# A change to a kernel

A Trainium2 kernel in raw Bass. Each change is traced through the code before it is run; then its result is given, and at the end why.

## The inputs

From the reference program:

~~~python
D_MODEL = 1024
BATCH = 1
SEQ = 512
DEPTH = 1
CHUNK = 64
Q_BLOCK = 128
DA_HEADS = 4
DA_HEAD_DIM = 64
DA_WIDTH = DA_HEADS * 2 * DA_HEAD_DIM
SB_HEADS = 8
SB_HEAD_DIM = 64
SB_WIDTH = SB_HEADS * SB_HEAD_DIM
MIX_WIDTH = DA_WIDTH + SB_WIDTH
IN_WIDTH = 3 * DA_WIDTH + 3 * SB_WIDTH
REL_BUCKETS = 32
REL_MAX_DIST = 128
N_GROUPS = 4
EXPERTS_PER_GROUP = 8
N_EXPERTS = N_GROUPS * EXPERTS_PER_GROUP
TOP_K = 2
EXPERT_HIDDEN = 512
MOE_BLOCK = 256
EPS = 1e-6
CTX_LEN = 256
GRID_W = 64
FOURIER_GROUPS = 4
FOURIER_GROUP_DIM = 128
FOURIER_WIDTH = FOURIER_GROUPS * FOURIER_GROUP_DIM
MLA_HEADS = 8
QK_NOPE_DIM = 64
QK_ROPE_DIM = 32
V_HEAD_DIM = 64
Q_LORA_RANK = 256
KV_LORA_RANK = 128
MIX_WIDTH_2 = FOURIER_WIDTH + MLA_HEADS * V_HEAD_DIM
KV_COL = FOURIER_WIDTH + Q_LORA_RANK
IN_WIDTH_2 = FOURIER_WIDTH + Q_LORA_RANK + KV_LORA_RANK + QK_ROPE_DIM
D_FF = -(-8 * D_MODEL // (3 * 256)) * 256
ROPE_BASE = 10000.0
NORM_EPS = 1e-6
_drawn_inputs = setup_inputs
def setup_inputs(seed=0):
    out = dict(first_inputs(seed))
    for name, value in second_inputs(seed + 1).items():
        if name != "x":
            out[name + "_2"] = value
    return out
def setup_inputs(seed=0):
    import zlib
    import numpy as np
    out = dict(_drawn_inputs(seed))
    spreads = {}
    factors = {'qn_g': 2.677,
     'kn_g': 3.153,
     'lam_q1': 62.068,
     'sb_out_g': 2.824,
     'b_router_g': 53.608,
     'b_router_e': 6.544,
     'ctx_2': 3.155,
     'g_q_a_2': 8.0,
     'g_kv_a_2': 2.978,
     'lam_k2': 2.77,
     'subln_g': 4.071,
     'g_ffn': 2.86,
     'b_ada_2': 3.83,
     'g_post_mix_2': 4.877,
     'g_pre_ffn_2': 3.261,
     'g_post_ffn_2': 4.54}
    for name, (base, spread) in spreads.items():
        noise = np.random.default_rng([zlib.crc32(name.encode()), seed]).standard_normal(out[name].shape)
        drawn = base * np.exp(spread * noise) if base else spread * noise
        out[name] = __import__('jax').numpy.asarray(drawn.astype(out[name].dtype))
    for name, factor in factors.items():
        out[name] = (out[name] * factor).astype(out[name].dtype)
    return out
~~~

## The kernel

This version passes the check below. Parts that the changes do not touch are left out, as marked.

~~~python
from contextlib import ExitStack
import numpy as np
import concourse.bass as bass
from concourse import mybir
F32 = mybir.dt.float32
F32R = mybir.dt.float32r
SBUF_BYTES = 229376
I32 = mybir.dt.int32
ALU = mybir.AluOpType
ACT = mybir.ActivationFunctionType
AX = mybir.AxisListType.X
EPS = 1e-6
# ... lines 13 to 20 left out
N_PARAM = 927
C_ID, C_BLK, C_ONE, C_NTRI, C_NONE, C_STRI, C_REV, C_IOTA, C_IE, C_THR, C_PERM, C_I99, C_THH, C_FOLD, C_END = (
    0, 128, 256, 384, 512, 640, 768, 896, 1024, 1056, 1064, 1192, 1200, 1208, 1272)
class Steps:
    def __init__(self, e, sem):
        self.e, self.sem, self.n = e, sem, 0
    def __call__(self, ins):
        self.n += 1
        ins.then_inc(self.sem, 1)
        self.e.wait_ge(self.sem, self.n)
# ... lines 31 to 36 left out
def mm(e, o, l, r, first, last):
    return e.matmul(o, l, r, start=first, stop=last, skip_group_check=True)
def acc(e, o, pairs):
    for k, (l, r) in enumerate(pairs):
# ... lines 41 to 46 left out
def program(nc, I, out):
    ctx = ExitStack()
    with ctx:
        body(nc, ctx, I, out)
def body(nc, ctx, I, out):
    base, end = {}, [-(-(SBUF_BYTES - nc.sbuf_bytes_remaining) // 32) * 32]
    def sb(name, shape, dt=F32):
# ... lines 54 to 56 left out
        return nc.alloc_sbuf_tensor_at(name, shape, dt, offset=base[name])
    def again(name, shape, on, at=0):
        return nc.alloc_sbuf_tensor_at(name, shape, F32R, offset=base[on] + 4 * at)
    def sem(name):
        return ctx.enter_context(nc.semaphore(name))
    ring = sb("ring", [128, NSLOT, SLOT])
    X = sb("X", [128, 4, 1024])
# ... lines 64 to 67 left out
    TMP = sb("TMP", [128, 4096])
    CST = sb("CST", [128, C_END])
    PRM = sb("PRM", [128, N_PARAM + 320])
# ... lines 71 to 75 left out
    P = [ps[:, b, :] for b in range(8)]
# ... lines 77 to 81 left out
    ntri = CST[:, C_NTRI:C_NTRI + 128]
    none = CST[:, C_NONE:C_NONE + 128]
    stri = CST[:, C_STRI:C_STRI + 128]
    rev = CST[:, C_REV:C_REV + 128]
    iota = CST[:, C_IOTA:C_IOTA + 128]
    iexp = CST[:, C_IE:C_IE + 32]
    thr, thh = CST[:, C_THR:C_THR + 7], CST[:, C_THH:C_THH + 7]
    i99 = CST[:, C_I99:C_I99 + 8]
    perm = CST[:, C_PERM:C_PERM + 128]
    fold, fold_t = (CST[:, C_FOLD + 32 * k:C_FOLD + 32 * k + 32] for k in range(2))
    at = [0]
    def prm(n):
        at[0] += n
        assert at[0] <= N_PARAM + 320
        return PRM[:, at[0] - n:at[0]]
    g_attn, g_ffn, g_pre, g_pref, g_post, g_postf = (prm(8) for _ in range(6))
    qg, kg, sbg, slg, kvg = (prm(1) for _ in range(5))
    qag = prm(2)
    bada = prm(48)
    cc = prm(16).rearrange("p (k r) -> p k r", r=2)
    lam = prm(256)
    brt = prm(36)
    WR = prm(512).rearrange("p (c n) -> p c n", c=8)
    RB = prm(4)[0:32, :]
    assert at[0] == N_PARAM
    MOD = prm(96).rearrange("p (k r) -> p k r", r=2)
    Am = prm(16).rearrange("p (k r) -> p k r", r=2)
    Af = prm(8)
    GPm, GPf = prm(8), prm(8)
    ss, rs = prm(4), prm(4)
    sso, rso = prm(16), prm(16)
    nlam = prm(1)
    lt = prm(4)
    mx, nm, zz, rz = (prm(6) for _ in range(4))
    gate = prm(8).rearrange("p (j t) -> p j t", j=2)
    S = prm(8).rearrange("p (j t) -> p j t", j=2)
    small = prm(64)
# ... lines 119 to 125 stand in the diff
    dq, dk, sq, sk = (B3[:, 2048 * m:2048 * m + 2048].rearrange("p (m n) -> p m n", m=4) for m in range(4))
    dv = B1[:, 0:2048].rearrange("p (t n) -> p t n", t=4)
    sv = B1[:, 2048:4096].rearrange("p (t n) -> p t n", t=4)
    ZERO = ring[0:64, 4, 0:1024]
    UH, UL = ([again(f"{n}{k}", [128, 1024], "ring", SLOT * 3 + 2048 * k + a) for k in range(2)] for n, a in (("UH", 0), ("UL", 1024)))
    NORM = [ring[:, 0, 1280:1792], LW[:, 0:512]]
    PROJ = (3, 4, 5, 2, 0, 1)
    TB = TO[:, 0:2048].rearrange("p (h n) -> p h n", h=4)
    SSQ = B2[:, 3584:4096]
    OD = TO[:, 2048:4096].rearrange("p (t n) -> p t n", t=4)
    CS = MISC[:, 0:256].rearrange("p (k r) -> p k r", r=32)
    lj, jk = MISC[:, 256:320], MISC[:, 320:448]
    ce = small[:, 0:16].rearrange("p (k r) -> p k r", r=2)
    AD = [B2[:, 2048 + 512 * g:2560 + 512 * g] for g in range(3)]
    E = [[TMP[:, 1024 * k + 512 * j:1024 * k + 512 * j + 512] for j in range(2)] for k in range(3)]
    WT = [TMP[:, 3072 + 512 * k:3584 + 512 * k] for k in range(2)]
    DA = [(qt, h) for qt in (3, 2, 1, 0) for h in range(4)]
    oT = B3[:, 4096:6144].rearrange("p (m n) -> p m n", m=4)
    LP = [TMP[:, 1280 * k:1280 * k + 1280] for k in range(2)]
    AE = [TMP[:, 2560:3840], ring[:, 4, 2560:3840], ring[:, 0, 0:1280]]
    LH = [again(f"LH{k}", [128, 1280], "ring", SLOT * 4 + 1280 * k) for k in range(2)]
    LL = [again(f"LL{k}", [128, 1280], "TMP", 1280 * k) for k in range(2)]
    TRI = again("TRI", [128, 256], "TMP", 3840)
    ntr, nor = TRI[:, 0:128], TRI[:, 128:256]
    off = [0, 512, 896, 1152]
    grp = [(0, 512), (512, 896), (896, 1280)]
    split = [(0, 512), (512, 896), (896, 1152)]
    blocks = [[0], [1], [2, 3]]
    odv = TO[:, 2048:4096].rearrange("p (g n) -> p g n", n=128)
    OHD, OLD = again("OHD", [128, 4, 512], "B23"), again("OLD", [128, 4, 512], "B1", 2048)
    OHS, OLS = again("OHS", [128, 4, 512], "B23", 4096 + 6144), again("OLS", [128, 4, 512], "B23", 4096 + 4096)
    WO = [(0, 2), (0, 3), (0, 0), (0, 1), (1, 0), (1, 1), (1, 2), (1, 3)]
    WO_BANKS = [[0, 1, 2, 3], [6, 7, 4, 5]]
    h2T = B3[:, 0:4096].rearrange("p (c n) -> p c n", c=8)
    LT = TMP[:, 3584:4096]
    OH = [B2[:, 512 * k:512 * k + 512].rearrange("p (t n) -> p t n", t=4) for k in range(2)]
    OHX = B2[:, 1024:1536].rearrange("p (t n) -> p t n", t=4)
    XT = [B2[:, 1536 + 1024 * k:2560 + 1024 * k].rearrange("p (c n) -> p c n", c=8) for k in range(2)]
    SL = TMP[0:64, 0:512]
    HG = [TMP[0:64, 512 + 512 * k:1024 + 512 * k] for k in range(2)]
    HT = [TMP[:, 1536 + 256 * k:1792 + 256 * k].rearrange("p (f n) -> p f n", f=4) for k in range(2)]
    YS = [TMP[:, 2048 + 512 * k:2560 + 512 * k] for k in range(2)]
# ... lines 168 to 172 left out
    def tmp(*shape):
        n = int(np.prod(shape))
        w = TMP[:, dat[0]:dat[0] + n]
# ... lines 176 to 189 left out
    OX = [TMP[:, 256 * j:256 * j + 256].rearrange("p (t n) -> p t n", t=4) for j in range(2)]
    XX = TMP[:, 512:1024].rearrange("p (c n) -> p c n", c=8)
    SX, HX, YX = TMP[0:64, 1024:1536], TMP[0:64, 1536:2048], TMP[:, 2304:2816]
    TX = TMP[:, 2048:2304].rearrange("p (f n) -> p f n", f=4)
# ... lines 194 to 198 left out
    jc = TMP[:, 0:1024]
    hT = B1[:, :].rearrange("p (c n) -> p c n", c=8)
    DR = [B2[:, 128 * k:128 * k + 128] for k in range(4)]
    FT = B3[:, 0:1281]
# ... lines 203 to 208 left out
    RC, RSn = TMP[:, 3072:3584], TMP[:, 3584:4096]
    qa = TO[:, 0:1024].rearrange("p (m n) -> p m n", m=2)
    QSQ, qden = [TMP[:, 0:512], TMP[:, 512:1024]], TMP[:, 0:512]
# ... lines 212 to 217 left out
    KSQ, KDEN = TMP[:, 1024:1536], TMP[:, 1536:2048]
    xr, ur = TMP[:, 0:512], TMP[:, 512:1024]
    gpm = TO[:, 0:1024]
    gpf = TMP[:, 3072:4096]
    DG = [B2[:, 2048 + 512 * n:2560 + 512 * n] for n in range(4)]
    UT = [TMP[:, 0:512], TMP[:, 2048:2560]]
    UO = [TMP[:, 2560:2816], TMP[:, 2816:3072]]
    AG, FS = [TMP[:, 512:1024], TMP[:, 1024:1536]], TMP[:, 1536:2048]
    AM = [B3[0:1, 1408:1536], B3[0:1, 1536:1664]]
    PT = [B[:, 0:3072].rearrange("p (k n) -> p k n", k=6) for B in (B1, B3)]
    E2 = [TMP[:, 768 * k:768 * k + 768] for k in range(3)]
    sc = 96.0 ** -0.5
    yt = TMP[:, 1024:2048]
    XH, XL = (again(n, [128, 8, 512], "ring", SLOT * k) for n, k in (("XH", 3), ("XL", 4)))
    WH = [again(f"WH{k}", [128, 2048], o, 0) for k, o in enumerate(("B1", "TO"))]
    WL = [again(f"WL{k}", [128, 2048], o, 2048) for k, o in enumerate(("B1", "TO"))]
    xn3 = B3[:, 4096:8192].rearrange("p (t n) -> p t n", t=4)
    HF = [TMP[:, 2048 + 256 * k:2304 + 256 * k] for k in range(4)]
    aT = B23[:, 0:11264].rearrange("p (f n) -> p f n", f=22)
    SG = [TMP[:, 2048 + 512 * k:2560 + 512 * k] for k in range(2)]
    items = [I["w_in"][m] for m in PROJ]
    I_ADA = len(items)
    items += [I["w_ada_2"][b] for b in range(12)]
    I_WO = len(items)
    items += [I["w_o"][h] for h in range(2)]
    I_EXP = len(items)
    for x in range(NE):
        items += [I["w1"][x], I["w3"][x], I["w2"][x]]
    I_IN2 = len(items)
    items += [I["w_in_2"][:, 0:3328], I["w_b_2"], I["w_in_2"][:, 3328:7424]]
    I_OUT = len(items)
    items += [I["w_out_2"][h] for h in range(2)]
    I_GU = len(items)
    items += [I["w_gu_2"][b] for b in range(11)]
    I_DN = len(items)
    items += [I["w_down_2"][:, 4096 * b:min(4096 * b + 4096, 22528)] for b in range(6)]
    where, before, landed = [], [], []
    line_up, count = [0, 1, 2], [0] * (NSLOT + 3)
    for i in range(len(items)):
        line_up = {I_EXP + 1: [4], I_EXP + 4: [3], I_EXP + 5: [NSLOT + 2, NSLOT + 1, NSLOT]}.get(i, []) + line_up
        if i == I_ADA:
            line_up = [1, 2, 0]
        if i == I_IN2:
            line_up = [k for k in line_up if k < 3]
        if i == I_EXP + 57:
            line_up.remove(NSLOT + 2)
        k = line_up.pop(0)
        line_up.append(k)
        before.append(max([j for j in range(i) if where[j] == k], default=None))
        where.append(k)
        count[k] += 16
        landed.append(count[k])
    last_in_TO = max(j for j in range(len(items)) if where[j] == NSLOT + 2)
    def slot_at(i, lo, hi):
        k = where[i]
        return ring[:, k, lo:hi] if k < NSLOT else (B3[:, 0:4096], B3[:, 4096:8192], TO)[k - NSLOT][:, lo:hi]
    def slot(i, n, cols, at=0):
        return slot_at(i, at, at + n * cols).rearrange("p (c n) -> p c n", c=n)
    i1, iw, i0 = I_IN2, I_IN2 + 1, I_IN2 + 2
    W1, W0 = slot(i1, 8, 416), slot(i0, 8, 512)
    WQ = slot(iw, 2, 768)
    WKV = slot_at(iw, 1536, 2560)
    WF, FC = slot_at(iw, 2560, 3072), slot_at(iw, 3072, 3328)
    wv = WKV[:, 512:1024]
    WO2 = [slot(I_OUT + h, 8, 512) for h in range(2)]
    slot_in = [sem(f"slot{k}_in") for k in range(NSLOT + 3)]
# ... lines 284 to 289 stand in the diff
        sem(n) for n in ("xT_mm", "hT_hi", "hT_lo", "proj_hi", "proj_lo", "proj_mm"))
    dn_act, dn_mm, dqk_out, dv_out, sq_out, sk_out, sv_out = (
        sem(n) for n in ("dn_act", "dn_mm", "dqk_out", "dv_out", "sq_out", "sk_out", "sv_out"))
    tb_set, lam_dot, lam_exp, lam_set, cs_exp, cs_set = (
        sem(n) for n in ("tb_set", "lam_dot", "lam_exp", "lam_set", "cs_exp", "cs_set"))
    da_s, da_max, da_exp, da_w, da_T, da_wt, da_o, od_out = (
        sem(n) for n in ("da_s", "da_max", "da_exp", "da_w", "da_T", "da_wt", "da_o", "od_out"))
    ada_mm, ada_row, ada_T, ada_mod, mod_set = (sem(n) for n in ("ada_mm", "ada_row", "ada_T", "ada_mod", "mod_set"))
    tri_set, sb_z, sb_log, sb_relu, sb_lsel, sb_split, sb_s, sb_exp, sb_asel, sb_o, sb_oT = (
        sem(n) for n in ("tri_set", "sb_z", "sb_log", "sb_relu", "sb_lsel", "sb_split", "sb_s", "sb_exp", "sb_asel", "sb_o", "sb_oT"))
    sbn_act, sbn_mm, sbn_out, od_sq, od_rs, od_nrm, od_T, od_hi, od_lo, so_hi, so_lo = (
        sem(n) for n in ("sbn_act", "sbn_mm", "sbn_out", "od_sq", "od_rs", "od_nrm", "od_T", "od_hi", "od_lo", "so_hi", "so_lo"))
    wo_hi, wo_lo, wo_mm, x1 = (sem(n) for n in ("wo_hi", "wo_lo", "wo_mm", "x1"))
    h2_sq, h2_rs, h2_T, h2c_act, h2c_dve, h2n, lg_mm, lg_cp, lg_T, rt_step, ms_set, rank_mm, s0_set = (
        sem(n) for n in ("h2_sq", "h2_rs", "h2_T", "h2c_act", "h2c_dve", "h2n", "lg_mm", "lg_cp", "lg_T", "rt_step", "ms_set", "rank_mm", "s0_set"))
    eg_sub, e2_sub, eg_exp, gate_set, si_set = (sem(n) for n in ("eg_sub", "e2_sub", "eg_exp", "gate_set", "si_set"))
    oh_set, ga_mm, ga_xt, up_mm, up_sl, up_hg, hg_T, ht_cp, dn_mm2, ys_cp = (
        sem(n) for n in ("oh_set", "ga_mm", "ga_xt", "up_mm", "up_sl", "up_hg", "hg_T", "ht_cp", "down_mm", "ys_cp"))
    y_out = [sem("y0_out"), sem("y1_out")]
    cleared = sem("cleared")
    ctx_in, cr_act, cr_dve, cT_mm, cT_dve = (sem(n) for n in ("ctx_in", "cr_act", "cr_dve", "cT_mm", "cT_dve"))
# ... lines 311 to 317 stand in the diff
                    sb_asel, sb_oT, sbn_act, sbn_mm, sbn_out, od_sq, od_rs, od_nrm, od_T, od_hi, od_lo, so_hi, so_lo, wo_hi, x1,
                    sb_o, wo_lo, wo_mm, h2_sq, h2_rs, h2_T, h2c_act, h2c_dve, lg_mm, lg_cp, lg_T]
    again_ = iter(spent)
    gb_in = [next(again_) for n in range(8)]
    ft_in, rope_in, out_done = (next(again_) for n in ("ft_in", "rope_in", "out_done"))
    xo, xo_act, xo_T, hT_dve, hT_act = (next(again_) for n in ("xo", "xo_act", "xo_T", "hT_dve", "hT_act"))
    qa_mm, qa_act, qa_dve, qn_mm, kv_mm, kr_act, kvn_act, kvn_mm, kvn_dve = (
        next(again_) for n in ("qa_mm", "qa_act", "qa_dve", "qn_mm", "kv_mm", "kr_act", "kvn_act", "kvn_mm", "kvn_dve"))
    qr_mm, q_dve, q_act, kr_mm, kr_dve, pos_mm, pos_act, pos_dve, tu_mm, tu_dve = (
        next(again_) for n in ("qr_mm", "q_dve", "q_act", "kr_mm", "kr_dve", "pos_mm", "pos_act", "pos_dve", "tu_mm", "tu_dve"))
    v_mm, v_act, k_mm, k_dve, k_act, kr_pool = (next(again_) for n in ("v_mm", "v_act", "k_mm", "k_dve", "k_act", "kr_pool"))
    dg_set, sp_mm, sp_cp, cw_mm, cw_cp, fi_mm, fi_cp, eo_set, fc_mm, fc_cp, ft_mm, ft_cp, fo_cp = (
        next(again_) for n in ("dg_set", "sp_mm", "sp_cp", "cw_mm", "cw_cp", "fi_mm", "fi_cp", "eo_set", "fc_mm", "fc_cp", "ft_mm", "ft_cp", "fo_cp"))
    ml_s, ml_max, ml_e, ml_n, ml_T, ml_pt, ml_o, ml_cat = (
        next(again_) for n in ("ml_s", "ml_max", "ml_e", "ml_n", "ml_T", "ml_pt", "ml_o", "ml_cat"))
    wout_mm, gm_act, gm_dve, x3_act, x3n = (next(again_) for n in ("wout_mm", "gm_act", "gm_dve", "x3_act", "x3n"))
    h3_T, h3_act, h3_dve, h3_hi, h3_lo = (next(again_) for n in ("h3_T", "h3_act", "h3_dve", "h3_hi", "h3_lo"))
    ws_hi, ws_lo, gu_mm, sg_act, at_dve, as_hi, as_lo, down_mm, gf_act, gf_dve = (
        next(again_) for n in ("ws_hi", "ws_lo", "gu_mm", "sg_act", "at_dve", "as_hi", "as_lo", "ffn_down_mm", "gf_act", "gf_dve"))
    def consumed(j):
        if j < I_ADA:
            return proj_lo, 4 * j + 4
        if j < I_WO:
            return ada_mm, j - I_ADA + 1
        if j < I_EXP:
            return wo_lo, 4 * (j - I_WO) + 4
        if j < I_IN2:
            return (dn_mm2 if (j - I_EXP) % 3 == 2 else up_mm), (j - I_EXP) // 3 + 1
        if j < I_OUT:
            return (kv_mm, 2) if j == i1 else (k_mm, 4) if j == iw else (fi_mm, 4)
        if j < I_GU:
            return wout_mm, 8
        if j < I_DN:
            return ws_lo, 2 * (j - I_GU) + 2
        return ws_lo, 22 + 2 * (j - I_DN) + 2
    def passes(step):
        def go(e):
            n = e.alloc_register("passes")
            e.reg_load(n, SMI[0:1, 8:9])
            with e.If_ne(n, 0):
                with e.Fori(0, e.snap(n, min_val=1, max_val=NOVF)):
                    step(e)
        return go
    def sp_pass(e):
        for s in (go_dve, go_pe, go_act):
            e.sem_inc(s, 1)
        e.wait_ge(ov_dve, 1)
        x = e.value_load(icell[:, 0:1], min_val=0, max_val=NE - 1)
        y = e.value_load(icell[:, 1:2], min_val=NE * CAP, max_val=(NTILE - 1) * CAP)
        e.dma_start(WX[0], I["w1"][bass.ds(x, 1)].rearrange("e p n -> p (e n)")).then_inc(ov_w1, 16)
        e.dma_start(WX[1], I["w3"][bass.ds(x, 1)].rearrange("e p n -> p (e n)")).then_inc(ov_w3, 16)
        e.dma_start(WX[2], I["w2"][bass.ds(x, 1)].rearrange("e p n -> p (e n)")).then_inc(ov_w2, 16)
        e.wait_ge(ov_act, 2)
        for h in range(2):
            e.dma_start(ydram[bass.ds(y, CAP), 512 * h:512 * h + 512], YX[64 * h:64 * h + 64, :]).then_inc(ov_y, 16)
        e.wait_ge(ov_y, 32)
        for s in (ov_dve, ov_pe, ov_act, ov_w1, ov_w3, ov_w2, ov_y):
            e.sem_clear(s)
    def sync(e):
        def load(i):
# ... lines 378 to 383 stand in the diff
        e.dma_start(bdram, brs).then_inc(brow_out, 16)
        e.wait_ge(brow_out, 16)
        for i in range(3, I_ADA + 2):
            e.wait_ge(*consumed(before[i]))
            load(i)
        e.wait_ge(proj_mm, 24)
        for h in range(4):
            e.dma_start(TB[:, h, :], bass.AP(tensor=bdram.tensor, offset=640 * h, ap=[[1, 128], [1, 512]])).then_inc(tbr_in, 16)
        e.wait_ge(sb_o, 4)
        e.wait_ge(dn_mm, 8)
        for i in range(I_ADA + 2, I_EXP + 1):
            e.wait_ge(*consumed(before[i]))
            load(i)
        e.wait_ge(zero_out, 16 * NOVF)
        load(I_EXP + 1)
        for i in range(I_EXP + 2, I_EXP + 4):
            e.wait_ge(*consumed(before[i]))
            load(i)
        e.wait_ge(wo_mm, 32)
        load(I_EXP + 4)
        load(I_EXP + 5)
        load(I_EXP + 6)
        e.wait_ge(lg_mm, 1)
        load(I_EXP + 7)
        for i in range(I_EXP + 8, i0):
            if i == I_EXP + 72:
                e.wait_ge(*consumed(last_in_TO))
                e.dma_start(crows, I["ctx_2"][0].rearrange("(t p) n -> p t n", p=128)).then_inc(ctx_in, 16)
            e.wait_ge(*consumed(before[i]))
            load(i)
        e.wait_ge(up_mm, 12)
        for s in spent:
            e.sem_clear(s)
        e.nop().then_inc(cleared, 1)
        for k in range(2):
            e.wait_ge(y_out[k], NE * 16)
# ... lines 420 to 424 left out
        e.dma_start(FT, I["FT"]).then_inc(ft_in, 16)
        e.dma_start(TMP[:, 3072:4096], I["ROPE"]).then_inc(rope_in, 16)
# ... lines 427 to 429 left out
        for k in range(4):
            for c, n in ((slice(0, 1024), 2),) if k < 3 else ((slice(0, 512), 2), (slice(512, 1024), 4)):
                e.wait_ge(gf_dve, 2 * k + n)
                e.dma_start(out[0, 128 * k:128 * k + 128, c], X[:, k, c]).then_inc(out_done, 16)
# ... lines 434 to 446 left out
                    for c in blocks[g]:
                        select(AE[(i - 1) % 3][:, off[c]:off[c] + 128]).then_inc(sb_asel, 1)
        e.wait_ge(si_set, 1)
        e.wait_ge(gate_set, 1)
        e.wait_ge(ov_done, 1)
        for k in range(4):
            for j in range(2):
                e.indirect_dma_start(out=GB[2 * k + j], out_offset=None, in_=ydram,
                                     in_offset=bass.IndirectOffsetOnAxis(ap=SI[:, j, k:k + 1], axis=0)).then_inc(gb_in[2 * k + j], 16)
        e.wait_ge(kr_dve, 3)
        e.wait_ge(cx_dve, 3)
        e.wait_ge(qa_dve, 2)
        for h in range(1, 8):
            e.tensor_copy(KB[h][64:96, :], KR).then_inc(kr_pool, 1)
    def pe_pass(e):
        e.wait_ge(go_pe, 1)
        e.sem_clear(go_pe)
        e.wait_ge(ov_dve, 1)
        for c in range(8):
            m = acc(e, P[0][:, 64 * c:64 * c + 64], [(xn[:, i, 128 * c:128 * c + 128], OX[0][:, i, :]) for i in range(4)])
        m.then_inc(ov_pe, 1)
        e.wait_ge(ov_dve, 2)
        e.wait_ge(ov_w1, 16)
        e.wait_ge(ov_w3, 16)
        for c in range(8):
            for r, w in ((64, WX1), (0, WX3)):
                m = mm(e, P[2][r:r + 64, :], XX[:, c, :], w[:, c, :], c == 0, c == 7)
        m.then_inc(ov_pe, 1)
        e.wait_ge(ov_dve, 3)
        for f in range(4):
            m = e.transpose(P[4][:, 64 * f:64 * f + 64], HX[:, 128 * f:128 * f + 128], ident[0:64, 0:64])
        m.then_inc(ov_pe, 1)
        e.wait_ge(ov_dve, 4)
        e.wait_ge(ov_w2, 16)
        for f in range(4):
            for h in range(2):
# ... lines 483 to 512 stand in the diff
                    e.wait_ge((sq_out, sk_out)[kind - 2], 4)
                e.wait_ge(proj_lo, n + 1)
                for k in range(4):
                    for c in range(2):
                        q = slice(128 * k, 128 * k + 128)
                        m = three(e, P[4 * (kind - 2) + k], HH[:, 2 * u + c, q], HL[:, 2 * u + c, q], hi[:, c, :], lo[:, c, :],
                                  u == 0 and c == 0, u == 3 and c == 1)
                m.then_inc(proj_mm, 1)
        def place(i, c):
            lo = 256 if c == 3 else 0
            return P[3 * (i % 2) + min(c, 2)][:, lo:lo + 512 - 128 * c]
        def below(i, o, tri, tri_r, d):
            n, k = 512 - 128 * d, i % 2
            if n >= 256:
                mm(e, o, tri_r, LH[k][:, off[d]:off[d] + n], False, True)
                return mm(e, o, tri_r, LL[k][:, off[d]:off[d] + n], False, True)
            return mm(e, o, tri, LP[k][:, off[d]:off[d] + n], False, True)
        def projection(j):
            n = 16 + j
            hi, lo = (w[n % 2][:, :].rearrange("p (c n) -> p c n", c=8) for w in (UH, UL))
            if j:
                e.wait_ge(dqk_out, j)
            e.wait_ge(proj_lo, n + 1)
            for c in range(8):
                m = three(e, P[6], hi[:, c, :], lo[:, c, :], HH[:, c, :], HL[:, c, :], c == 0, c == 7)
            m.then_inc(proj_mm, 1)
        def head_norm(j):
            if j >= 3 and j % 2:
                e.wait_ge(sb_oT, (j - 1) // 2)
            e.wait_ge(dn_act, 3 * j + 1)
            mm(e, P[7], blk, NORM[0], True, True).then_inc(dn_mm, 1)
        e.wait_ge(sv_out, 4)
        for i in range(10):
            if i == 1:
                e.wait_ge(dv_out, 4)
            if i < 8:
# ... lines 549 to 571 left out
            if i >= 3 and i % 2:
# ... lines 573 to 577 left out
                for c in range(4):
                    for j, x in enumerate((2 * m, 2 * m + 1)):
# ... lines 580 to 675 left out
        for c in range(8):
            if c == 0:
                e.wait_ge(x1, 8)
            for k in range(4):
                t = e.transpose(P[c][:, 128 * k:128 * k + 128], X[:, k, 128 * c:128 * c + 128], ident)
# ... lines 681 to 696 left out
        def gather(p):
# ... lines 698 to 701 left out
            for n in range(2):
                if p:
                    e.wait_ge(ga_xt, 2 * p - 1 + n)
                for q in range(4):
                    c = 4 * n + q
                    m = acc(e, P[n][:, 128 * q:128 * q + 128], [(xn[:, i, 128 * c:128 * c + 128], OH[k][:, i, :]) for i in range(4)])
# ... lines 708 to 783 left out
        for k in range(4):
            e.wait_ge(xo_act, 4 * k + 4)
            for h in range(2):
                for q in range(4):
                    m = mm(e, P[2 * k + h][:, 128 * q:128 * q + 128], X[:, k, 512 * h + 128 * q:512 * h + 128 * q + 128], DR[k], True, True)
# ... lines 789 to 997 left out
            elif f == 3 or f == 4:
                e.wait_ge(h3_dve, 8)
                e.wait_ge(h3_act, 8)
            if f >= 5 or f == 2:
                e.wait_ge(at_dve, max(f - 3, 1))
            gate_up(f, slice(0, 512), (b, b + 1), lambda c: None)
        def down(f, k, w, q):
            x = f % 8
            wh, wl = (v[w][:, :].rearrange("p (c n) -> p c n", c=2) for v in (WH, WL))
            e.wait_ge(as_lo, f + 1)
            for h in range(2):
                m = three(e, P[2 * k + h], XH[:, x, 128 * k:128 * k + 128], XL[:, x, 128 * k:128 * k + 128],
                          wh[:, q, 512 * h:512 * h + 512], wl[:, q, 512 * h:512 * h + 512], f == 0, f == 21)
            m.then_inc(down_mm, 1)
        for g in range(9):
            e.wait_ge(ws_lo, 22 + g + 1)
            for q in range(2):
                for k in range(4):
                    if g == 0 and q == 0:
                        e.wait_ge(at_dve, (19, 20, 21, 22)[k])
                    down(2 * g + q, k, g % 2, q)
        e.wait_ge(ws_lo, 33)
        for k, qs in ((0, (0, 1)), (1, (0, 1)), (0, (2, 3)), (1, (2, 3)), (2, range(4)), (3, range(4))):
            for q in qs:
                down(18 + q, k, (9 + q // 2) % 2, q % 2)
    def act_pass(e):
        e.wait_ge(go_act, 1)
        e.sem_clear(go_act)
        e.wait_ge(ov_pe, 2)
        e.activation(SX, P[2][64:128, :], ACT.Silu).then_inc(ov_act, 1)
        e.wait_ge(ov_pe, 4)
        e.activation(YX, P[6], ACT.Copy).then_inc(ov_act, 1)
    def scalar(e):
        def ln_exp_table():
            e.add_instruction(mybir.InstLoadActFuncSet(
                name=nc.get_next_instruction_name(), engine=e.engine, act_func_set_id=LN_EXP, ins=[], outs=[]))
        def ln(dst, src, n):
# ... lines 1035 to 1055 stand in the diff
            if u == 0:
                e.wait_ge(slot_in[where[n // 4]], landed[n // 4])
            if n >= 2:
                e.wait_ge(proj_mm, n - 1)
            e.activation(UH[n % 2][:, :].rearrange("p (c n) -> p c n", c=src.shape[1]), src, ACT.Copy).then_inc(proj_hi, 1)
        e.wait_ge(prm_in, 16)
        for c in range(8):
            if c == 2:
                proj_high(0)
            e.wait_ge(xT_mm, c + 1)
            e.activation(HH[:, c, :], P[c], ACT.Identity, scale=g_attn[:, c:c + 1]).then_inc(hT_hi, 1)
        for n in range(16):
            if n == 1:
                e.wait_ge(zero_set, 1)
                e.wait_ge(lam_dot, 2)
                e.activation(lt[:, 2:4], lt[:, 0:2], ACT.Exp).then_inc(lam_exp, 1)
                e.activation(ce, cc, ACT.Exp, scale=-1.0).then_inc(cs_exp, 1)
            if n:
                e.dma_start(ydram[CAP * (NE + n - 1):CAP * (NE + n), :], ZERO).then_inc(zero_out, 16)
            proj_high(n + 1)
            if 1 <= n <= 4:
                e.wait_ge(proj_mm, n)
                e.activation(sq[:, n - 1, :], P[n - 1], ACT.Copy, scale=0.125).then_inc(sq_out, 1)
            if n == 12:
                e.wait_ge(proj_mm, 12)
                for k in range(4):
                    e.activation(sv[:, k, :], P[k], ACT.Copy).then_inc(sv_out, 1)
        def logs(i, g):
            lo, hi = grp[g]
            d, n = LP[i % 2][:, lo:hi], 9 * i + 3 * (2 - g)
            if i >= 2:
                e.wait_ge(sb_s, 3 * (i - 2) + 3)
            e.wait_ge(sb_z, 3 * i + 3 - g)
            e.activation(d, P[3 * (i % 2) + g][:, 0:hi - lo], ACT.Abs).then_inc(sb_log, 1)
            e.wait_ge(sb_log, n + 1)
            e.activation(d, d, ACT.Exp, scale=-1.0).then_inc(sb_log, 1)
            e.wait_ge(sb_log, n + 2)
# ... lines 1093 to 1099 left out
        for i in range(9):
# ... lines 1101 to 1103 left out
            if j >= 0:
# ... lines 1105 to 1107 left out
                e.activation(NORM[0], P[6], ACT.Square).then_inc(dn_act, 1)
# ... lines 1109 to 1144 left out
        def so_square(m):
# ... lines 1146 to 1148 left out
            e.activation(SSQ, oT[:, m, :], ACT.Square).then_inc(sbn_act, 1)
# ... lines 1150 to 1158 left out
        def od_high(n):
            qt = 3 - n
            e.wait_ge(od_T, n + 1)
            e.activation(OHD[:, :, 128 * qt:128 * qt + 128], P[5].rearrange("p (m n) -> p m n", m=4), ACT.Identity, scale=slg).then_inc(od_hi, 1)
        e.wait_ge(lam_set, 3)
        e.wait_ge(sb_o, 4)
        for i in range(18):
# ... lines 1166 to 1173 left out
            if i < 16:
                w, k = 128 * DA[i][0] + 128, i % 3
                e.wait_ge(da_max, 3 * i + 3)
                for j in range(2):
                    e.activation(E[k][j][:, 0:w], E[k][j][:, 0:w], ACT.Exp, bias=nm[:, 2 * k + j:2 * k + j + 1],
                                 accum_out=zz[:, 2 * k + j:2 * k + j + 1]).then_inc(da_exp, 1)
# ... lines 1180 to 1208 left out
        for k in range(4):
            e.wait_ge(x1, 5 + k)
            e.activation(junk, X[:, k, :], ACT.Square, accum_out=ss[:, k:k + 1]).then_inc(h2_sq, 1)
            e.wait_ge(h2_sq, k + 1)
        ln(rs, ss, 1024).then_inc(h2_rs, 1)
        e.wait_ge(h2_rs, 1)
        rsqrt(rs).then_inc(h2_rs, 1)
        for c in range(1, 8, 2):
            e.wait_ge(h2_T, c + 1)
            e.activation(h2T[:, c, :], P[c], ACT.Identity, scale=g_ffn[:, c:c + 1]).then_inc(h2c_act, 1)
        e.wait_ge(h2_rs, 2)
        for k in range(4):
            e.activation(xn[:, k, :], X[:, k, :], ACT.Identity, scale=rs[:, k:k + 1]).then_inc(h2n, 1)
# ... lines 1222 to 1226 left out
        for x in range(NE + 1):
            if x == 24:
                ln_exp_table()
                e.wait_ge(ctx_in, 16)
                for k in range(2):
                    e.activation(TMP[:, 3072:4096], crows[:, k, :], ACT.Square, accum_out=sso[:, k:k + 1]).then_inc(cr_act, 1)
# ... lines 1233 to 1253 left out
        e.activation(LW[:, 0:256], P[0][:, 0:256], ACT.Square).then_inc(cx_act, 1)
# ... lines 1255 to 1265 left out
        def turned_rows(k):
            e.wait_ge(xo_T, 2 * k + 2)
            for c in range(4, 8):
                e.activation(hT[:, c, 128 * k:128 * k + 128], P[2 * k + 1][:, 128 * c - 512:128 * c - 384], ACT.Identity,
                             scale=Am[:, c, 0:1], bias=MOD[:, c, 0:1]).then_inc(hT_act, 1)
        ln_exp_table()
        e.wait_ge(ov_done, 1)
        for k in range(4):
            e.wait_ge(xo, 2 * k + 2)
            e.activation(jc, X[:, k, :], ACT.Square, accum_out=ss[:, k:k + 1]).then_inc(xo_act, 1)
            e.wait_ge(xo_act, 4 * k + 1)
            ln(rs[:, k:k + 1], ss[:, k:k + 1], 1024).then_inc(xo_act, 1)
            e.wait_ge(xo_act, 4 * k + 2)
            rsqrt(rs[:, k:k + 1]).then_inc(xo_act, 1)
            e.wait_ge(xo_act, 4 * k + 3)
            e.activation(DR[k], ident, ACT.Identity, scale=rs[:, k:k + 1]).then_inc(xo_act, 1)
# ... lines 1282 to 1285 left out
        for m in range(2):
            e.wait_ge(qa_mm, m + 1)
            e.activation(QSQ[m], P[m], ACT.Square).then_inc(qa_act, 1)
# ... lines 1289 to 1294 left out
        e.activation(KSQ, P[3], ACT.Square).then_inc(kvn_act, 1)
# ... lines 1296 to 1319 left out
        for m, b in enumerate((6, 7, 0, 1)):
# ... lines 1321 to 1352 left out
        for i in range(34):
# ... lines 1354 to 1364 left out
            if i < 32:
# ... lines 1366 to 1373 left out
                e.activation(E2[k], psf[:, 512 * p:512 * p + 768], ACT.Exp, bias=nm[:, k:k + 1], scale=sc,
                             accum_out=zz[:, k:k + 1]).then_inc(ml_e, 1)
# ... lines 1376 to 1393 left out
        def modulated_half(s):
            r = slice(256 * s, 256 * s + 256)
            for c in range(9):
                if c in (2, 3, 6, 7):
# ... lines 1398 to 1401 left out
                    e.activation(HF[c % 4], P[b][:, 256 * (c % 2):256 * (c % 2) + 256], ACT.Identity,
                                 scale=Af[:, c:c + 1], bias=MOD[:, 24 + c:25 + c, 0]).then_inc(h3_act, 1)
# ... lines 1404 to 1407 left out
        def row_rms(y, k, done, n):
            e.activation(junk, y, ACT.Square, accum_out=ss[:, k:k + 1]).then_inc(done, 1)
            e.wait_ge(done, n + 1)
            ln(rs[:, k:k + 1], ss[:, k:k + 1], 1024).then_inc(done, 1)
            e.wait_ge(done, n + 2)
            rsqrt(rs[:, k:k + 1]).then_inc(done, 1)
        for k in range(4):
# ... lines 1415 to 1421 left out
            row_rms(X[:, k, :], k, x3_act, 3 * k)
# ... lines 1423 to 1438 left out
            e.activation(XH[:, f % 8, :], aT[:, f, :], ACT.Copy).then_inc(as_hi, 1)
        for f in range(4):
            rows_high(f)
        for g in range(9):
            ffn_high(22 + g + 1)
            for q in range(2):
                if 2 * g + q + 4 < 22:
                    rows_high(2 * g + q + 4)
        ffn_high(32)
        for k in range(4):
            e.wait_ge(down_mm, (78, 80, 84, 88)[k])
            row_rms(psf[:, 1024 * k:1024 * k + 1024], k, gf_act, 3 * k)
    def v_pass(e):
        e.wait_ge(go_dve, 1)
        e.sem_clear(go_dve)
        step = Steps(e, ov_step)
        step(e.tensor_scalar(itf, itf, 1.0, None, ALU.add))
        step(e.tensor_scalar(cmpx, incl[0:1, :], itf[0:1, :], None, ALU.is_le))
        step(e.tensor_reduce(cell[:, 0:1], cmpx, AX, ALU.add))
        step(e.tensor_scalar(cell[:, 1:2], itf[0:1, :], float(CAP), float(NE * CAP), ALU.mult, ALU.add))
        step(e.tensor_copy(icell, cell))
        step(e.tensor_scalar(basex, itf, -float(CAP), -float(NE * CAP), ALU.mult, ALU.add))
        for j in range(2):
            step(e.scalar_tensor_tensor(out=OX[j], in0=bc(S[:, j, :], CAP), scalar=basex, in1=mid(iota[:, 0:CAP], 4),
                                        op0=ALU.add, op1=ALU.is_equal))
        e.tensor_tensor(OX[0], OX[0], OX[1], ALU.add).then_inc(ov_dve, 1)
        e.wait_ge(ov_pe, 1)
        e.tensor_tensor(XX, P[0].rearrange("p (c n) -> p c n", c=8), bc(g_ffn, CAP), ALU.mult).then_inc(ov_dve, 1)
        e.wait_ge(ov_act, 1)
        e.tensor_tensor(HX, P[2][0:64, :], SX, ALU.mult).then_inc(ov_dve, 1)
        e.wait_ge(ov_pe, 3)
        e.tensor_copy(TX, P[4][:, 0:256].rearrange("p (f n) -> p f n", f=4)).then_inc(ov_dve, 1)
        e.sem_clear(ov_step)
    def vector(e):
        def minus(dst, src, high):
            return e.tensor_tensor(dst, src, high, ALU.subtract)
# ... lines 1475 to 1488 stand in the diff
            hi, lo = (x[n % 2][:, :].rearrange("p (c n) -> p c n", c=src.shape[1]) for x in (UH, UL))
            e.wait_ge(proj_hi, n + 1)
            minus(lo, src, hi).then_inc(proj_lo, 1)
        for c in range(8):
            if c == 2:
                proj_low(0)
            e.wait_ge(hT_hi, c + 1)
            times(HL[:, c, :], P[c], g_attn[:, c:c + 1], HH[:, c, :], ALU.subtract).then_inc(hT_lo, 1)
# ... lines 1497 to 1502 stand in the diff
                    e.wait_ge(lam_dot, j + 1)
            if n == 2:
                e.wait_ge(lam_exp, 1)
                e.tensor_tensor(nlam, lt[:, 3:4], lt[:, 2:3], ALU.subtract).then_inc(lam_set, 1)
                e.wait_ge(lam_set, 1)
                e.tensor_scalar(nlam, nlam, -0.2, None, ALU.add).then_inc(lam_set, 1)
                e.tensor_scalar(slg, slg, 0.8, None, ALU.mult).then_inc(lam_set, 1)
                e.wait_ge(cs_exp, 1)
                step = Steps(e, cs_set)
                step(e.tensor_scalar(ce, ce, 1.0, None, ALU.add))
                step(e.reciprocal(ce, ce))
                step(e.memset(CS, 0.0))
                e.tensor_tensor(CS[:, :, 0:2], cc, ce, ALU.mult).then_inc(cs_set, 1)
                e.tensor_copy(TRI[:, :], CST[:, C_NTRI:C_NTRI + 256]).then_inc(tri_set, 1)
            if 5 <= n <= 8:
                if n == 5:
                    e.wait_ge(brow_out, 16)
                e.wait_ge(proj_mm, n)
                e.tensor_copy(sk[:, n - 5, :], P[n - 1]).then_inc(sk_out, 1)
        e.wait_ge(proj_mm, 16)
        for k in range(4):
            e.tensor_copy(dv[:, k, :], P[4 + k]).then_inc(dv_out, 1)
        e.wait_ge(qg_set, 1)
        e.wait_ge(zero_out, 16 * NOVF)
        for i in range(10):
            for g in (2, 1, 0):
                if i < 8:
                    k, (lo, hi), (a, b) = i % 2, grp[g], split[g]
                    d, n = LP[k][:, lo:hi], 3 * i + 2 - g
                    e.wait_ge(sb_log, 3 * n + 3)
                    e.scalar_tensor_tensor(out=d, in0=P[3 * k + g][:, 0:hi - lo], scalar=0.0, in1=d, op0=ALU.max,
                                           op1=ALU.add).then_inc(sb_relu, 1)
                    e.wait_ge(sb_lsel, 4 * i + 4 - g)
                    e.tensor_copy(LH[k][:, a:b], LP[k][:, a:b]).then_inc(sb_split, 1)
                    e.wait_ge(sb_split, 2 * n + 1)
                    minus(LL[k][:, a:b], LP[k][:, a:b], LH[k][:, a:b]).then_inc(sb_split, 1)
# ... lines 1539 to 1574 left out
        e.wait_ge(tbr_in, 64)
# ... lines 1576 to 1632 left out
        for n in range(2, 10):
# ... lines 1634 to 1644 left out
            if n in (5, 9):
                h = n // 4 - 1
                for k in range(4):
                    xs = X[:, k, 512 * h:512 * h + 512]
# ... lines 1649 to 1671 left out
        tt(L, pl[:, :, 0:36], bc(rs, 36), ALU.mult)
        tt(L2, pl[:, :, 64:100], bc(rs, 36), ALU.mult)
# ... lines 1674 to 1682 left out
        for j, hot in enumerate((oh1, oh2)):
# ... lines 1684 to 1735 left out
        for k, sh in enumerate((1, 2, 4, 8, 16)):
# ... lines 1737 to 1807 left out
        for k in range(4):
            for j in range(2):
# ... lines 1810 to 1812 left out
                times(X[:, k, :], GB[2 * k + j], gate[:, j, k:k + 1], X[:, k, :], ALU.add).then_inc(xo, 1)
# ... lines 1814 to 1828 left out
        for k, d in enumerate((CW, SW)):
# ... lines 1830 to 1854 left out
        for m, b in enumerate((6, 7, 0, 1)):
            e.wait_ge(k_mm, m + 1)
            e.tensor_copy(KB[2 * m][0:64, 256:768], P[b][0:64, :]).then_inc(k_dve, 1)
        for n, g in enumerate((GPm, GPm, GPf, GPf)):
# ... lines 1859 to 1934 left out
        def gained(k, gp, c, done, n):
            times(yt[:, c], psf[:, 1024 * k:1024 * k + 1024][:, c], rs[:, k:k + 1], gp[:, c], ALU.mult).then_inc(done, 1)
            e.wait_ge(done, n + 1)
            e.tensor_tensor(X[:, k, c], X[:, k, c], yt[:, c], ALU.add).then_inc(done, 1)
        e.wait_ge(sp_cp, 4)
        for k in range(4):
# ... lines 1941 to 1949 left out
            e.tensor_scalar(xn3[:, k, :], X[:, k, :], rs[:, k:k + 1], None, ALU.mult).then_inc(x3n, 1)
# ... lines 1951 to 1979 left out
def constants():
# ... lines 1981 to 2021 left out
    return {"CST": c, "OHB": ohb, "FT": ft, "ROPE": np.tile(rope, (4, 1))}
# ... lines 2023 to 2064 left out
def kernel(**inputs):
# ... lines 2066 to 2068 left out
    arrays, I = {}, {}
# ... lines 2070 to 2073 left out
    given["PRM"] = packed(host)
    for n, a in given.items():
        arrays[f"in_{n}"] = a
        I[n] = nc.dram_tensor(f"in_{n}", a.shape, mybir.dt.from_np(a.dtype), kind="ExternalInput").ap()
    out = nc.dram_tensor("out_0", (1, 512, 1024), F32, kind="ExternalOutput").ap()
    program(nc, I, out)
    r = _run(nc, [arrays], core_ids=[0])
    return r.results[0]["out_0"]
~~~

## The check

Each version is built for the chip and then run in the instruction-level simulator with its race detector on. The run must end, and the outputs must be finite and agree with the reference within bounds. A version can fail by a data race, a semaphore race, a deadlock, NaN or inf, wrong values, a read of memory that it has not written, or a refusal by the build. The simulator fills memory that was never written with NaN and refuses most reads of bytes that still belong to an earlier tile.

## Change 1, to the kernel above

~~~diff
--- before.py
+++ after.py
@@ -119,7 +119,7 @@
     epsc = prm(1)
     incl = prm(32)
     xn = B1[:, :].rearrange("p (t n) -> p t n", t=4)
-    junk = TMP[:, 0:1024]
+    junk, JX = TMP[:, 0:1024], TMP[:, 1024:2048]
     OHB = TMP[0:32, 3072:3712]
     brs = B3[0:4, 6144:6784]
     HH, HL = (again(n, [128, 8, 512], o) for n, o in (("HH", "B23"), ("HL", "TO")))
@@ -284,6 +284,7 @@
     x_in = [sem(f"x{t}_in") for t in range(4)]
     prm_in, cst_in, ohb_in, brow_out, tbr_in, zero_out = (
         sem(n) for n in ("prm_in", "cst_in", "ohb_in", "brow_out", "tbr_in", "zero_out"))
+    x_sq, xs_act = sem("x_sq"), sem("xs_act")
     eps_set, zero_set, x_rstd, xn_act, xn_dve, qg_set, brow_mm, brow_cp = (
         sem(n) for n in ("eps_set", "zero_set", "x_rstd", "xn_act", "xn_dve", "qg_set", "brow_mm", "brow_cp"))
     xT_mm, hT_hi, hT_lo, proj_hi, proj_lo, proj_mm = (
@@ -311,7 +312,7 @@
     cx_mm, cx_act, cx_dve = (sem(n) for n in ("cx_mm", "cx_act", "cx_dve"))
     go_dve, go_pe, go_act, ov_dve, ov_pe, ov_act, ov_w1, ov_w3, ov_w2, ov_y, ov_step, ov_done = (
         sem(n) for n in ("go_dve", "go_pe", "go_act", "ov_dve", "ov_pe", "ov_act", "ov_w1", "ov_w3", "ov_w2", "ov_y", "ov_step", "ov_done"))
-    spent = x_in + [prm_in, cst_in, ohb_in, brow_out, tbr_in, zero_out, eps_set, x_rstd, xn_act, xn_dve, qg_set, brow_mm, brow_cp,
+    spent = x_in + [prm_in, cst_in, ohb_in, brow_out, tbr_in, zero_out, eps_set, x_rstd, x_sq, xs_act, xn_act, xn_dve, qg_set, brow_mm, brow_cp,
                     xT_mm, hT_hi, hT_lo, proj_hi, proj_lo, proj_mm, dn_act, dn_mm, dqk_out, dv_out, sq_out, sk_out, sv_out,
                     tb_set, lam_dot, lam_exp, lam_set, cs_exp, cs_set, da_s, da_max, da_exp, da_w, da_T, da_wt, da_o, od_out,
                     ada_mm, ada_row, ada_T, ada_mod, tri_set, sb_z, sb_log, sb_relu, sb_lsel, sb_split, sb_s, sb_exp,
@@ -378,6 +379,7 @@
             e.dma_start(slot_at(i, 0, items[i].shape[1]), items[i]).then_inc(slot_in[where[i]], 16)
         for t in range(4):
             e.dma_start(X[:, t, :], I["x"][0, 128 * t:128 * t + 128, :]).then_inc(x_in[t], 16)
+        e.dma_start(PRM[:, 0:N_PARAM], I["PRM"]).then_inc(prm_in, 16)
         for i in range(3):
             load(i)
         e.wait_ge(brow_cp, 2)
@@ -483,30 +485,34 @@
                 m = mm(e, P[6][64 * h:64 * h + 64, :], TX[:, f, :], WX2[:, f, 512 * h:512 * h + 512], f == 0, f == 3)
         m.then_inc(ov_pe, 1)
     def tensor(e):
-        e.wait_ge(ohb_in, 16)
-        e.wait_ge(prm_in, 16)
-        mm(e, P[6][0:4, :], RB, OHB[:, 0:512], True, True)
-        mm(e, P[7][0:4, 0:128], RB, OHB[:, 512:640], True, True).then_inc(brow_mm, 1)
-        e.wait_ge(xn_act, 2)
-        e.wait_ge(xn_dve, 2)
         e.wait_ge(cst_in, 16)
-        for c in range(8):
-            if c == 6:
-                e.wait_ge(brow_cp, 2)
-            for k in range(4):
+        for k in range(4):
+            if k == 2:
+                e.wait_ge(xn_act, 1)
+            else:
+                e.wait_ge(xn_dve, (1, 2, 0, 3)[k])
+            for c in range(8):
                 t = e.transpose(P[c][:, 128 * k:128 * k + 128], xn[:, k, 128 * c:128 * c + 128], ident)
-            t.then_inc(xT_mm, 1)
+                if k == 3:
+                    t.then_inc(xT_mm, 1)
         for n in range(16):
             kind, u = n // 4, n % 4
             hi, lo = UH[n % 2][:, :], UL[n % 2][:, :]
             if kind < 2:
                 hi, lo = (w.rearrange("p (c n) -> p c n", c=8) for w in (hi, lo))
+                if n == 6:
+                    e.wait_ge(brow_cp, 2)
                 e.wait_ge(proj_lo, n + 1)
                 for c in range(8):
                     if n == 0:
                         e.wait_ge(hT_lo, c + 1)
                     m = three(e, P[n], hi[:, c, :], lo[:, c, :], HH[:, c, :], HL[:, c, :], c == 0, c == 7)
                 m.then_inc(proj_mm, 1)
+                if n == 0:
+                    e.wait_ge(ohb_in, 16)
+                    e.wait_ge(prm_in, 16)
+                    mm(e, P[6][0:4, :], RB, OHB[:, 0:512], True, True)
+                    mm(e, P[7][0:4, 0:128], RB, OHB[:, 512:640], True, True).then_inc(brow_mm, 1)
             else:
                 hi, lo = (w.rearrange("p (c n) -> p c n", c=2) for w in (hi, lo))
                 if u == 0:
@@ -1035,21 +1041,23 @@
             return e.activation(dst, src, ACT.Ln, scale=1.0 / n, bias=epsc[0:src.shape[0], :])
         def rsqrt(dst):
             return e.activation(dst, dst, ACT.Exp, scale=-0.5)
-        e.dma_start(PRM[:, 0:N_PARAM], I["PRM"]).then_inc(prm_in, 16)
         e.dma_start(CST[:, :], I["CST"]).then_inc(cst_in, 16)
         e.dma_start(OHB, I["OHB"]).then_inc(ohb_in, 16)
         ln_exp_table()
         e.wait_ge(eps_set, 1)
         for t in range(4):
-            e.wait_ge(x_in[t], 16)
-            e.activation(junk, X[:, t, :], ACT.Square, accum_out=ss[:, t:t + 1]).then_inc(x_rstd, 1)
-            e.wait_ge(x_rstd, 3 * t + 1)
+            if t % 2:
+                e.wait_ge(x_sq, t // 2 + 1)
+            else:
+                e.wait_ge(x_in[t], 16)
+                e.activation(junk, X[:, t, :], ACT.Square, accum_out=ss[:, t:t + 1]).then_inc(xs_act, 1)
+                e.wait_ge(xs_act, t // 2 + 1)
             ln(rs[:, t:t + 1], ss[:, t:t + 1], 1024).then_inc(x_rstd, 1)
-            e.wait_ge(x_rstd, 3 * t + 2)
+            e.wait_ge(x_rstd, 2 * t + 1)
             rsqrt(rs[:, t:t + 1]).then_inc(x_rstd, 1)
-        e.wait_ge(x_rstd, 12)
-        for k in (1, 3):
-            e.activation(xn[:, k, :], X[:, k, :], ACT.Identity, scale=rs[:, k:k + 1]).then_inc(xn_act, 1)
+            if t == 2:
+                e.wait_ge(x_rstd, 6)
+                e.activation(xn[:, 2, :], X[:, 2, :], ACT.Identity, scale=rs[:, 2:3]).then_inc(xn_act, 1)
         def proj_high(n):
             w, u = slot(n // 4, 8, 512), n % 4
             src = w[:, 2 * u:2 * u + 2, :] if n // 4 in (2, 3) else w[:, :, 128 * u:128 * u + 128]
@@ -1475,14 +1483,17 @@
         def times(dst, src, s, other, op1):
             return e.scalar_tensor_tensor(out=dst, in0=src, scalar=s, in1=other, op0=ALU.mult, op1=op1)
         e.memset(epsc, EPS).then_inc(eps_set, 1)
-        for k in (0, 2):
-            e.wait_ge(x_rstd, 3 * k + 3)
+        for j, k in enumerate((0, 1, 3)):
+            if j < 2:
+                t = 2 * j + 1
+                e.wait_ge(x_in[t], 16)
+                if j:
+                    e.wait_ge(x_sq, 1)
+                e.tensor_tensor_reduce(JX, X[:, t, :], X[:, t, :], 1.0, 0.0, ALU.mult, ALU.add, ss[:, t:t + 1]).then_inc(x_sq, 1)
+            e.wait_ge(x_rstd, 2 * k + 2)
             e.tensor_scalar(xn[:, k, :], X[:, k, :], rs[:, k:k + 1], None, ALU.mult).then_inc(xn_dve, 1)
         e.wait_ge(prm_in, 16)
         e.tensor_scalar(qg, qg, 0.125, None, ALU.mult).then_inc(qg_set, 1)
-        e.wait_ge(brow_mm, 1)
-        e.tensor_copy(brs[:, 0:512], P[6][0:4, :]).then_inc(brow_cp, 1)
-        e.tensor_copy(brs[:, 512:640], P[7][0:4, 0:128]).then_inc(brow_cp, 1)
         def proj_low(n):
             w, u = slot(n // 4, 8, 512), n % 4
             src = w[:, 2 * u:2 * u + 2, :] if n // 4 in (2, 3) else w[:, :, 128 * u:128 * u + 128]
@@ -1497,6 +1508,9 @@
         for n in range(16):
             proj_low(n + 1)
             if n == 0:
+                e.wait_ge(brow_mm, 1)
+                e.tensor_copy(brs[:, 0:512], P[6][0:4, :]).then_inc(brow_cp, 1)
+                e.tensor_copy(brs[:, 512:640], P[7][0:4, 0:128]).then_inc(brow_cp, 1)
                 for j in range(2):
                     e.tensor_tensor_reduce(lj, lam[:, 128 * j:128 * j + 64], lam[:, 128 * j + 64:128 * j + 128], 1.0, 0.0,
                                            ALU.mult, ALU.add, lt[:, j:j + 1]).then_inc(lam_dot, 1)
~~~

### Trace

1. Hunks in order.
- `JX = TMP[:, 1024:2048]` is added beside `junk`.
- Semaphores `x_sq` and `xs_act` are added and put into `spent` after `x_rstd`.
- The PRM DMA moves from the scalar queue to the sync queue, after the X loads.
- tensor: the bias-row matmuls (`RB`, `OHB` into P[6], P[7]) move to after projection n=0. The transposes become k-outer with `xT_mm` only at k==3. The `brow_cp` wait moves to n==6.
- scalar: squares only for t=0,2 with `xs_act`; ln and rsqrt for all t at two `x_rstd` counts each; xn[2] only.
- vector: sums of squares for t=1,3 into JX and `ss`; xn[0], xn[1], xn[3]; the bias-row copies move into the n==0 iteration.

2. Memory of JX. TMP columns 1024 to 2047 are untouched by `junk` (0 to 1023), `OHB` (3072 to 3711) and `TRI` (3840 on). `LP` covers 0 to 2559, but it is first written in `logs` after `sb_z`, which comes after projections that depend on xn. Two writes of JX occur: t=1 and t=3, with `e.wait_ge(x_sq, 1)` between them. Nothing reads JX, so only write order matters, and that wait gives it.

3. Scalar counts. t=0: wait `x_in[0]`, Square, `xs_act`=1, wait 1, ln makes `x_rstd`=1, `wait_ge(x_rstd, 1)`, rsqrt makes 2. t=1: `wait_ge(x_sq, 1)`, ln makes 3, wait 3, rsqrt 4. t=2: Square makes `xs_act`=2, wait `t // 2 + 1`=2, ln 5, wait 5, rsqrt 6, then `wait_ge(x_rstd, 6)` and xn[2], `xn_act`=1. t=3: `wait_ge(x_sq, 2)`, ln 7, wait 7, rsqrt 8.
Can a wait be met by the wrong increments? All `x_rstd` increments come from ScalarE, whose queue the Trainium skill (PSUM page) calls strict FIFO, so counts rise in program order. `junk` is rewritten at t=2 after the wait on `xs_act` 1.

4. Vector counts. j=0: wait `x_in[1]`, reduce into ss[:,1], `x_sq`=1, then `wait_ge(x_rstd, 2)` for xn[0]. j=1: wait `x_in[3]`, `x_sq` 1, reduce, `x_sq`=2, wait `x_rstd` 4, xn[1]. j=2: no reduce, wait `x_rstd` 8, xn[3], `xn_dve`=3.
A cycle? Scalar t=1 needs `x_sq` 1, which needs only x_in[1]. Vector k=0 needs `x_rstd` 2, available without vector. Vector k=1 needs 4, reached after `x_sq` 1. Scalar t=3 needs `x_sq` 2, which vector reaches after `x_rstd` 2. No loop. Vector k=0 reads X[:,0] without its own x_in wait, but `x_rstd` 2 follows the scalar Square that waited `x_in[0]`. Likewise xn[1] and xn[3] follow vector's own x_in waits. xn[2] on scalar follows x_in[2].

5. Operands of the new reduce. It has the same argument order as the existing `e.tensor_tensor_reduce(lj, ..., 1.0, 0.0, ALU.mult, ALU.add, lt[:, j:j + 1])`. Both inputs are SBUF from partition 0, so the differing-quadrant hang of the VectorE page does not arise. The value is the sum of squares in fp32, as ACT gave; ln then divides by 1024 through `scale=1.0 / n`. `epsc` is set before, closed by `eps_set`. In this norm all four ss columns have exactly one writer: 0 and 2 by ACT, 1 and 3 by DVE.

6. PRM move. The DMA writes columns 0 to 926; `ss`, `rs`, `epsc` lie beyond 927, so early writes there do not overlap. Readers: vector `qg` waits `prm_in`, scalar waits `prm_in` before `g_attn`, tensor waits `prm_in` before `RB`. Vector reads `g_attn` after its own `prm_in` wait. Sync issues it unconditionally. Closed.

7. Transposes. PE waits `cst_in`, then k=0: `xn_dve` 1, k=1: 2, k=2: `xn_act` 1, k=3: `xn_dve` 3. Those counts match xn[0], xn[1], xn[2], xn[3]. Each writes P[c] columns 128k. Could a later transpose's flag damage earlier columns of the bank? The PSUM page says only bits are cleared, not data, and nothing accumulates here. `xT_mm` reaches c+1 when bank c has its fourth block; matmuls complete in program order. Scalar then reads P[c] while PE writes banks above c only, so banks never meet.

8. Bias-row matmuls in the new place. P[6] and P[7] hold transposed xn until scalar and vector have read them. In n=0 the loop reaches `e.wait_ge(hT_lo, c + 1)` at c=7, so `hT_lo` is 8; vector's read of P[7] is done, and it came after `hT_hi` 8, so scalar's too. PE then writes P[6][0:4] and P[7][0:4]. Without that wait this would collide; with it the order holds.
The vector copies wait `brow_mm` 1, carried by the second matmul, which completes after the first. PE meanwhile works on P[1] to P[5]. At n=6, `e.wait_ge(brow_cp, 2)` precedes the write of P[6], and n=7 follows it in PE order.

9. Does the late bias row stall anything? Vector: `proj_low(1)` comes first and needs `proj_hi` 2; scalar's `proj_high(1)` has no `proj_mm` wait. Then `brow_mm` needs PE n=0: `proj_lo` 1, `hT_lo` 8, `ohb_in`, `prm_in`, all earlier or DMA. Scalar at n=1 waits `lam_dot` 2, which vector gives after the copies. PE n=1 needs `proj_lo` 2, already given. Sync waits `brow_cp` 2 after load(0..2); load(3) is first needed at n=12, so it is not needed by n=0. At n=5 vector waits `brow_out` 16, which sync issues after `brow_cp`. No cycle. `zero_set`'s increment is left out; its wait is unchanged.

10. Bytes of `brs` and `OHB` living longer. `brs` is B3 6144 to 6783; `sk` starts at B3 6144 and its first write at n=5 follows `brow_out`. `sq` ends at 6143. HH is on B23 0 to 4095, and `OHB` at TMP 3072 is overlapped only by later `AE` (2560 to 3839), whose writes follow sb scores and so follow PE's brow matmuls. B1 holds xn until the transposes; sv and dv come at n=12 and after n=15.

11. Semaphore bookkeeping. The earlier `spent` list holds 82 entries, and the `again_` names also count 82; now 84 entries serve 82 names, and all are cleared together after `up_mm` 12. The waits on `x_sq` and `xs_act` precede the projections on which the experts rest. The printed total is about 137 against 256 per core.

12. Weighing. Removed waits: `xn_act` 2 and `xn_dve` 2 are replaced by the per-k counts; `x_rstd` 12 has no printed waiter left. No fault was found. The riskiest new access is PE's write of P[6] and P[7] after n=0, closed by `e.wait_ge(hT_lo, c + 1)` at c=7 and, on the far side, `e.wait_ge(brow_cp, 2)` at n==6. Forecast: the version should pass; the residual doubt is in unprinted lines that might use the moved semaphores.

Verdict before the run: it passes the check (chance of passing: 90 in 100).

### Result

The version passed the check.

## Why change 1 passed

A near version failed with a data race:

~~~text
RaceCondition: Single-core race (core 0)
WRITE(TMP_54) without proper synchronization with prior op WRITE(TMP_54) which is DVE instruction #2, but this WRITE is only synchronized with DVE instructions through #1.
Prior Instruction I-2304 : DVE TENSOR_TENSOR_REDUCE wait:S[x1_in]>=16 out=[dt.float32@TMP_54_set+1024:[[4096, 128], [1, 1024]], dt.float32@PRM_56_set+1064:[[1247, 128], [1, 1]]] in=[dt.float32@X_50_set+1024:[[4096, 128], [1, 1024]], dt.float32@X_50_set+1024:[[4096, 128], [1, 1024]], 0, 1] isa_opcode=174 verify=True op_name=TENSOR_TENSOR_REDUCE rd1_en=True subdim=0 shape=CustomDveShape.TTSS imm2=0.0 row=1 perf_max=0 stateful=False 
[cut]
~~~

From that version to this one:

~~~diff
--- before.py
+++ after.py
@@ -1488,4 +1488,6 @@
                 t = 2 * j + 1
                 e.wait_ge(x_in[t], 16)
+                if j:
+                    e.wait_ge(x_sq, 1)
                 e.tensor_tensor_reduce(JX, X[:, t, :], X[:, t, :], 1.0, 0.0, ALU.mult, ALU.add, ss[:, t:t + 1]).then_inc(x_sq, 1)
             e.wait_ge(x_rstd, 2 * k + 2)
~~~

`tensor_tensor_reduce` must write a full product, so both sums of squares, t=1 and t=3, write the whole of `JX`, TMP columns 1024 to 2047. They are the closest new conflict: two DVE writes of the same bytes. In this version `if j: e.wait_ge(x_sq, 1)` stands before the second reduce, so the first has completed when the second starts.

The near version lacks those two lines. Its message names the first reduce, I-2304, output `TMP_54_set+1024`, accumulator `PRM_56_set+1064` (`ss[:, 1:2]`), as DVE instruction #2, and says the later write is synchronized only through #1. That fits the code: #1 is the `memset` of `epsc`, reached through `eps_set` and scalar's t=0 chain to `e.wait_ge(x_rstd, 2 * k + 2)` with k=0. The t=0 chain says nothing about the reduce. The later writer is cut from the message; it is likely the t=3 reduce, the only other writer of `JX`.

The rule comes from the message: program order on DVE does not count as synchronization. The VectorE page agrees that instructions of one engine can need a semaphore. No printed line reads `JX`, so the overlap would hardly change an output; what the chip does was not run.

The remaining chains hold: ss columns 0 and 2 from ACT, 1 and 3 from DVE, and the bias-row matmuls lie behind `hT_lo` 8.

The trace in hindsight. The forecast was right. Step 2 decided it: it found the two writes of `JX` and the wait between them, which the near version shows to be needed. Step 12 ranked the P[6] and P[7] writes as riskier; step 8's closing of them holds.

Step 7 is false in "PE writes banks above c only": projection n=0 writes P[0] once `hT_lo` is 1 and `proj_lo` is 1, while scalar may still read P[2] to P[7]; those are different banks, so the conclusion stands.

Step 10 is false in "overlapped only by later `AE`": `WT[0]`, TMP 3072 to 3583, and `LT`, from 3584, among others, overlap `OHB` too, all used later.

Step 4 is false in "available without vector": scalar waits for `eps_set`, which vector's `memset` of `epsc` gives; that `memset` stands first in vector's order, so there is still no loop.

Recounted: 82 and 82, then 84; 137 takes NSLOT as 5, which is not printed. Step 9 left `zero_set` to unseen lines.

To carry over. When a reduction moved to the VectorE writes a scratch product that nobody reads, check that two such writes to the same scratch have a semaphore wait or an explicit drain between them, since the checker does not take the VectorE's program order as synchronization.
